# A change to a kernel

A Trainium2 kernel in Tile for eight cores. Each change is traced through the code before it is run; then its result is given, and at the end why.

## The inputs

From the reference program:

~~~python
D_MODEL = 1024
BATCH = 1
SEQ = 2048
DEPTH = 1
EXPAND = 2
D_MIX = EXPAND * D_MODEL
D_FOURIER = D_MIX // 2
D_GLA = D_MIX - D_FOURIER
N_FOURIER_GROUPS = 4
FOURIER_GROUP = D_FOURIER // N_FOURIER_GROUPS
N_GLA_HEADS = 4
D_GLA_KEY = D_GLA // 2
GLA_HEAD_K = D_GLA_KEY // N_GLA_HEADS
GLA_HEAD_V = D_GLA // N_GLA_HEADS
GATE_RANK = 16
GATE_LOGIT_NORMALIZER = 16.0
CHUNK = 64
EPS = 1e-6
SPLIT_SIZES = (D_FOURIER, D_FOURIER, D_GLA_KEY, D_GLA_KEY, D_GLA, D_GLA, GATE_RANK, GATE_RANK)
D_IN_PROJ = D_FOURIER * 2 + D_GLA_KEY * 2 + D_GLA * 2 + GATE_RANK * 2
kernel_name = "hymba_fnet_bigla_adaln_encoder"
_drawn_inputs = setup_float32
def setup_float32(seed: int = 0) -> dict:
    key = jax.random.key(0)
    ks = jax.random.split(key, 16)
    f32 = jnp.float32
    nrm = lambda k, shape, s: jax.random.normal(k, shape, f32) * s
    return {
        "x": nrm(ks[0], (BATCH, SEQ, D_MODEL), 1.0),
        "c": nrm(ks[1], (BATCH, D_MODEL), 1.0),
        "norm_g": 1.0 + nrm(ks[2], (DEPTH, D_MODEL), 0.02),
        "w_ada": nrm(ks[3], (DEPTH, D_MODEL, 3 * D_MODEL), D_MODEL ** -0.5),
        "b_ada": nrm(ks[4], (DEPTH, 3 * D_MODEL), 0.02),
        "w_in": nrm(ks[5], (DEPTH, D_MODEL, D_IN_PROJ), D_MODEL ** -0.5),
        "w_fmap": nrm(ks[6], (DEPTH, N_FOURIER_GROUPS, FOURIER_GROUP, FOURIER_GROUP), FOURIER_GROUP ** -0.5),
        "w_af": nrm(ks[7], (DEPTH, GATE_RANK, D_GLA_KEY), GATE_RANK ** -0.5),
        "b_af": nrm(ks[8], (DEPTH, D_GLA_KEY), 0.1),
        "w_ab": nrm(ks[9], (DEPTH, GATE_RANK, D_GLA_KEY), GATE_RANK ** -0.5),
        "b_ab": nrm(ks[10], (DEPTH, D_GLA_KEY), 0.1),
        "gla_norm_g": 1.0 + nrm(ks[11], (DEPTH, D_GLA), 0.02),
        "w_out": nrm(ks[12], (DEPTH, D_MIX, D_MODEL), D_MIX ** -0.5),
        "final_g": 1.0 + nrm(ks[13], (D_MODEL,), 0.02),
    }
def setup_float32(seed=0):
    import zlib
    import numpy as np
    out = dict(_drawn_inputs(seed))
    spreads = {}
    factors = {'norm_g': 3.886, 'b_af': 4.513, 'b_ab': 3.995, 'gla_norm_g': 8.0, 'final_g': 2.733}
    for name, (base, spread) in spreads.items():
        noise = np.random.default_rng([zlib.crc32(name.encode()), seed]).standard_normal(out[name].shape)
        drawn = base * np.exp(spread * noise) if base else spread * noise
        out[name] = __import__('jax').numpy.asarray(drawn.astype(out[name].dtype))
    for name, factor in factors.items():
        out[name] = (out[name] * factor).astype(out[name].dtype)
    return out
def setup_inputs():
    return {k: jnp.asarray(v).astype(jnp.bfloat16) for k, v in setup_float32(0).items()}
~~~

## The kernel

This version passes the check below. Lines that stand in the diff are not repeated here, as marked.

~~~python
import numpy as np
import ml_dtypes
import concourse.bass as bass
from concourse import mybir
from concourse.libnrt import PhysicalAddress
from concourse.replica_groups import get_dma_mask_from_physical, logical_to_physical_core_id
BF = mybir.dt.bfloat16
F32 = mybir.dt.float32
AF = mybir.ActivationFunctionType
OP = mybir.AluOpType
ALL = ("core_a", "core_b", "hbm")
EPS = 1e-6
def input_shard_spec():
    return {
        "x": (None, ALL, None),
        "w_ada": (None, None, ALL),
        "b_ada": (None, ALL),
        "w_fmap": (None, ("core_a", "core_b"), None, "hbm"),
    }
def _consts():
    l = np.arange(512, dtype=np.float64)
    m = np.arange(512, dtype=np.float64)
    ce = np.cos(2 * np.pi * np.outer(l, m) / 1024)
    co = np.cos(2 * np.pi * np.outer(l, 2 * m + 1) / 2048)
    se = np.sin(2 * np.pi * np.outer(l, m) / 1024)
    so = np.sin(2 * np.pi * np.outer(l + 1, 2 * m + 1) / 2048)
    dft = np.stack([ce, co, se, so])
    dft = dft.reshape(4, 4, 128, 512).transpose(2, 0, 1, 3).reshape(128, 8192)
    j = np.arange(256, dtype=np.float64)
    ang = 2 * np.pi * np.outer(j, j) / 256
    sc = 1.0 / np.sqrt(2048.0 * 256.0)
    cd = np.stack([np.cos(ang) * sc, np.sin(ang) * sc])
    cd = cd.reshape(2, 2, 128, 256).transpose(2, 0, 1, 3).reshape(128, 1024)
    s = np.arange(128)
    ident = np.eye(128)
    alt = np.where(np.arange(512) % 2 == 0, 1.0, -1.0)
    small = np.zeros((128, 128 + 512 + 1))
    small[:, :128] = ident
    small[0, 128:640] = alt
    small[:, 640] = alt[:128]
    mb = (s[:, None] > s[None, :]).astype(np.int16)
    bf = ml_dtypes.bfloat16
    return dft.astype(bf), cd.astype(bf), small.astype(bf), mb
def kernel(tc, ins, outs):
    nc = tc.nc
    dft_np, cd_np, small_np, mb_np = _consts()
    dft_d = nc.inline_tensor(dft_np, name="c_dft")
    cd_d = nc.inline_tensor(cd_np, name="c_cd")
    small_d = nc.inline_tensor(small_np, name="c_small")
    mb_d = nc.inline_tensor(mb_np, name="c_mb")
    V, S, T, G, Y = nc.vector, nc.scalar, nc.tensor, nc.gpsimd, nc.sync
    with (
        tc.sbuf_pool(name="sb", bufs=1) as sb,
        tc.sbuf_pool(name="wp", bufs=10) as wp,
# ... lines 55 to 65 stand in the diff
            chain.append(i)
            return i
        modall = sb.tile([128, 8, 3], F32, name="modall")
        urecv = sb.tile([128, 2, 8, 256], BF, name="urecv")
        srecv32 = sb.tile([128, 8, 130], F32, name="srecv")
        srecv = srecv32[:].bitcast(BF)
        sin = sb.tile([128, 8, 256], BF, name="sin")
        yf = sb.tile([128, 8, 256], BF, name="yf")
        recv = nc.dram_tensor("recv_d", [2, 8, 128, 1024], BF)
        with tc.collective(
            replica_groups=[list(range(8))],
# ... lines 77 to 110 stand in the diff
            rmask = sb.tile([128, 1024], BF, name="rmask")
            V.memset(rmask[:], 1.0)
            V.memset(rmask[:].rearrange("p (a b) -> p a b", b=64)[:, :, 0:1], 0.0)
            def wload(c0):
                t = wp.tile([128, 8, 256], BF, name="wpiece")
                load(t[:], wsrc[:, :, c0:c0 + 256])
                return t
            ca = sb.tile([128, 8], BF, name="ca")
            S.activation(ca[:], c_sb[:], AF.Silu)
            pm = ps.tile([128, 512], F32, name="mm")
            for m in range(3):
                for k in range(8):
                    T.matmul(pm[:, m:m + 1], lhsT=wada[:, k, m * 128:(m + 1) * 128], rhs=ca[:, k:k + 1],
                             start=(k == 0), stop=(k == 7))
            pv = ps.tile([128, 1024], BF, name="aux")
# ... lines 126 to 133 stand in the diff
            junk = sb.tile([128, 1024], BF, name="junk")
# ... lines 135 to 146 stand in the diff
                for kk in range(4):
                    k = half * 4 + kk
                    for t in range(2):
                        T.transpose(px[:, kk * 256 + t * 128: kk * 256 + (t + 1) * 128],
                                    xn[:, t, k * 128:(k + 1) * 128], ident)
                for kk in range(4):
                    k = half * 4 + kk
                    if kk % 2 == 0:
                        V.tensor_scalar(hT[:, k, :], px[:, kk * 256:(kk + 1) * 256], s1[:, k:k + 1],
                                        modv[:, k:k + 1], OP.mult, OP.add)
                    else:
                        S.activation(hT[:, k, :], px[:, kk * 256:(kk + 1) * 256], AF.Identity,
                                     bias=modv[:, k:k + 1], scale=s1[:, k:k + 1])
            def proj2(w):
                p = ps.tile([128, 512], F32, name="mm")
                for j in range(2):
# ... lines 163 to 168 stand in the diff
                T.matmul(pg[0:32, 0:256], lhsT=wg[:, k, :], rhs=hT[:, k, :], start=(k == 0), stop=(k == 7))
            gT = sb.tile([32, 256], BF, name="gT")
            S.copy(gT[:], pg[0:32, 0:256])
            negb = sb.tile([128, 8], F32, name="negb")
            V.tensor_scalar(negb[:], vec[:, 11:19], -1.0, None, OP.mult)
            sp = sb.tile([128, 2, 4, 256], F32, name="sp", tag="g_e")
            for d in range(2):
                for hp in range(2):
                    pl = ps.tile([128, 512], F32, name="mm")
                    for hh in range(2):
                        h = hp * 2 + hh
                        T.matmul(pl[:, hh * 256:(hh + 1) * 256], lhsT=waf[:, d, h * 128:(h + 1) * 128], rhs=gT[:],
                                 start=True, stop=True)
                    for hh in range(2):
                        h = hp * 2 + hh
                        S.activation(sp[:, d, h, :], pl[:, hh * 256:(hh + 1) * 256], AF.Softplus,
                                     bias=negb[:, d * 4 + h:d * 4 + h + 1], scale=-1.0)
            kq = {}
            for nm, c0 in (("k", 2560), ("q", 2048)):
                kq[nm] = sb.tile([128, 4, 256], BF, name=nm + "T")
            for i in range(2):
                p = proj2(wload(2560 + i * 256))
                V.tensor_copy(kq["k"][:, 2 * i:2 * i + 2, :].rearrange("p a b -> p (a b)"), p[:])
            usend = sb.tile([128, 8, 512], BF, name="usend", tag="g_c")
            for g in range(4):
                p = proj2(wload(g * 256))
                S.copy(usend[:, 2 * g, :], p[:])
                V.tensor_copy(usend[:, 2 * g + 1, :], usend[:, 2 * g, :])
            n = cc.remote_dma_broadcast_einops(
                urecv[:], usend[:].rearrange("p s (j t) -> p s j t", j=2),
                remote_sem=cc.sems[1], rearrange="R p S j t -> S p j R t")
            cc.wait_inc(cc.sems[1], n, acquire=[urecv[:]])
            C = sb.tile([128, 2, 4, 256], F32, name="C", tag="g_d")
            spf = sp[:].rearrange("p d h t -> p d (h t)")
            Cf = C[:].rearrange("p d h t -> p d (h t)")
# ... lines 204 to 215 stand in the diff
                S.activation(ep[:, d, :], D[:, d, :], AF.Exp, scale=1.0 / 16)
                S.activation(em[:, d, :], D[:, d, :], AF.Exp, scale=-1.0 / 16)
                V.tensor_tensor(ki[:, d, :], kq["k"][:].rearrange("p h t -> p (h t)"), ep[:, d, :], OP.mult)
                S.activation(sm["ref"][:, d, :], C64[:, d, :, ri], AF.Exp, scale=-1.0 / 16)
                S.activation(sm["ela"][:, d, :], C64[:, d, :, li], AF.Exp, scale=-1.0 / 16)
                S.activation(sm["elr"][:, d, :], D64[:, d, :, li], AF.Exp, scale=-1.0 / 16)
            def v5(t, d):
                return t[:, d, :].rearrange("p (h b e) -> p h b e", h=4, b=2)
            skd = sb.tile([128, 2, 16], F32, name="skd")
            skx = sb.tile([128, 2, 16], F32, name="skx")
            sqb = sb.tile([128, 2, 16], F32, name="sqb")
            sqc = sb.tile([128, 2, 16], F32, name="sqc")
            dblk = sb.tile([128, 2, 4, 2], F32, name="dblk")
            dcore = sb.tile([128, 2, 4], F32, name="dcore")
            for d in range(2):
                a, b = (0, 1) if d == 0 else (1, 0)
                ref, ela, elr = v5(sm["ref"], d), v5(sm["ela"], d), v5(sm["elr"], d)
                kd_, kx_, qb_, qc_ = v5(skd, d), v5(skx, d), v5(sqb, d), v5(sqc, d)
                V.tensor_tensor(kd_[:, :, :, a], elr[:, :, :, a], ela[:, :, :, b], OP.mult)
                V.tensor_copy(kd_[:, :, :, b], elr[:, :, :, b])
                V.tensor_tensor(kx_[:, :, :, a], elr[:, :, :, a], ref[:, :, :, b], OP.mult)
                V.memset(kx_[:, :, :, b], 1.0)
                V.tensor_copy(qb_[:, :, :, a], ref[:, :, :, a])
                V.tensor_tensor(qb_[:, :, :, b], ref[:, :, :, b], ela[:, :, :, a], OP.mult)
                V.tensor_tensor(dblk[:, d], ela[:, :, :, 0], ela[:, :, :, 1], OP.mult)
                V.tensor_tensor(dcore[:, d], dblk[:, d, :, 0], dblk[:, d, :, 1], OP.mult)
                V.tensor_copy(qc_[:, :, a, :], qb_[:, :, a, :])
                V.tensor_tensor(qc_[:, :, b, :], qb_[:, :, b, :],
                                dblk[:, d, :, a].unsqueeze(2).to_broadcast([128, 4, 2]), OP.mult)
            def bmul(eng, out, in_, sc):
# ... lines 246 to 264 stand in the diff
                pt = ps.tile([128, 1024], BF, name="aux")
                for h in range(4):
                    for b in range(2):
                        o = (h * 2 + b) * 128
                        T.transpose(pt[:, o:o + 128], kd[:, d, o:o + 128], ident)
                V.tensor_copy(kdT[:, d].rearrange("p h b c -> p (h b c)"), pt[:])
            dloc = sb.tile([128, 2, 4, 256], BF, name="dloc")
            ssend32 = sb.tile([128, 8, 130], F32, name="ssend", tag="g_h")
            ssend = ssend32[:].bitcast(BF)
            for h in range(4):
                for d in range(2):
                    pd = ps.tile([128, 512], F32, name="mm")
                    first, last = (0, 1) if d == 0 else (1, 0)
                    for b in (first, last):
                        T.matmul(pd[:, b * 256:(b + 1) * 256], lhsT=kdT[:, d, h, b, :], rhs=vt[:, h, b, :],
                                 start=True, stop=True)
                    S.copy(dloc[:, d, h, :], pd[:, first * 256:(first + 1) * 256])
                    V.scalar_tensor_tensor(
                        ssend[:, 2 * h:2 * h + 2, d * 128:(d + 1) * 128],
                        dloc[:, d, h, :].rearrange("p (s c) -> p s c", s=2),
                        dblk[:, d, h, last:last + 1],
                        pd[:, last * 256:(last + 1) * 256].rearrange("p (s c) -> p s c", s=2),
                        OP.mult, OP.add)
                sd = ssend32[:, 2 * h:2 * h + 2, 128:130]
                V.tensor_copy(sd, dcore[:, :, h].unsqueeze(1).to_broadcast([128, 2, 2]))
# ... lines 290 to 296 stand in the diff
                for d in range(2):
                    r = i if d == 0 else 7 - i
                    nx = r + 1 if d == 0 else r - 1
                    cs = slice(d * 128, (d + 1) * 128)
                    if i == 0:
                        V.tensor_copy(pre[:, nx, cs], srecv[:, r, cs])
                    else:
                        V.scalar_tensor_tensor(pre[:, nx, cs], pre[:, r, cs],
                                               srecv32[:, r, 128 + d:129 + d],
                                               srecv[:, r, cs], OP.mult, OP.add)
            n = cc.remote_dma_broadcast_einops(sin[:], pre[:], remote_sem=cc.sems[3],
                                               rearrange="R p S c -> S p R c")
            cc.wait_inc(cc.sems[3], n, acquire=[sin[:]])
            cd = sb.tile([128, 2, 2, 256], BF, name="cd")
            load(cd[:].rearrange("p a b c -> p (a b c)"), cd_d[:, :])
            wf = sb.tile([128, 2, 128], BF, name="wf")
            load(wf[:], ins["w_fmap"][0, 0].rearrange("(k p) d -> p k d", p=128))
            AB = sb.tile([128, 2, 2, 128], BF, name="AB")
            pab = ps.tile([128, 512], F32, name="mm")
            for a in range(2):
                for ct in range(2):
                    o = (a * 2 + ct) * 128
                    for jt in range(2):
                        T.matmul(pab[:, o:o + 128], lhsT=cd[:, a, jt, ct * 128:(ct + 1) * 128], rhs=wf[:, jt, :],
                                 start=(jt == 0), stop=(jt == 1))
            S.copy(AB[:].rearrange("p a b c -> p (a b c)"), pab[:])
            for i in range(2):
                p = proj2(wload(2048 + i * 256))
                S.mul(kq["q"][:, 2 * i:2 * i + 2, :].rearrange("p a b -> p (a b)"), p[:], 128.0 ** -0.5)
            dftm = sb.tile([128, 4, 4, 512], BF, name="dftm")
            dfv = dftm[:].rearrange("p a k n -> p (a k n)")
# ... lines 328 to 334 stand in the diff
            V.tensor_copy(ue[:, :, 0:1], U[:, :, 0:1])
            V.tensor_copy(ue[:, :, 1024:1025], U[:, :, 1024:1025])
            V.tensor_tensor(ue[:, :, 1:1024], U[:, :, 1:1024], U[:, :, 2047:1024:-1], OP.add)
            V.tensor_tensor(uo[:, :, 1:1024], U[:, :, 1:1024], U[:, :, 2047:1024:-1], OP.subtract)
            fold = sb.tile([128, 4, 2, 512], BF, name="fold", tag="g_c")
            V.tensor_tensor(fold[:, 0], ue[:, :, 0:512], ue[:, :, 1024:512:-1], OP.add)
            V.tensor_tensor(fold[:, 1], ue[:, :, 0:512], ue[:, :, 1024:512:-1], OP.subtract)
            V.tensor_tensor(fold[:, 2], uo[:, :, 0:512], uo[:, :, 1024:512:-1], OP.subtract)
            V.tensor_tensor(fold[:, 3, :, 0:511], uo[:, :, 1:512], uo[:, :, 1023:512:-1], OP.add)
            V.tensor_copy(fold[:, 3, :, 511:512], uo[:, :, 512:513])
            PQ = sb.tile([128, 4, 512], BF, name="PQ", tag="g_g")
            pq_e = sb.tile([1, 128], BF, name="pq_e")
            for f in range(4):
                p = ps.tile([128, 512], F32, name="mm")
                for lt in range(4):
                    for jt in range(2):
                        T.matmul(p[:, lt * 128:(lt + 1) * 128], lhsT=fold[:, f, jt, lt * 128:(lt + 1) * 128],
                                 rhs=AB[:, 0 if f < 2 else 1, jt, :], start=(jt == 0), stop=(jt == 1))
                S.copy(PQ[:, f, :], p[:])
            pe_ = ps.tile([128, 512], F32, name="aux")
            for jt in range(2):
                T.matmul(pe_[0:1, 0:128], lhsT=ue[:, jt, 512:513], rhs=AB[:, 0, jt, :], start=(jt == 0), stop=(jt == 1))
            S.copy(pq_e[:], pe_[0:1, 0:128])
            dps = []
            for f in (2, 0, 3, 1):
                p = ps.tile([128, 512], F32, name="mm")
                for lt in range(4):
                    T.matmul(p[:], lhsT=PQ[:, f, lt * 128:(lt + 1) * 128], rhs=dftm[:, f, lt, :],
                             start=(lt == 0), stop=(lt == 3 and f != 0))
                if f == 0:
                    T.matmul(p[:], lhsT=pq_e[:], rhs=small[0:1, 128:640], start=False, stop=True)
                dps.append(p)
            px_ = ps.tile([128, 512], F32, name="aux")
            for lt in range(4):
                T.matmul(px_[:, 0:1], lhsT=PQ[:, 0, lt * 128:(lt + 1) * 128], rhs=small[:, 640:641],
                         start=(lt == 0), stop=False)
            T.matmul(px_[:, 0:1], lhsT=pq_e[:], rhs=ones[0:1, 0:1], start=False, stop=True)
            sev, cev, sod, cod = dps
            sevs = sb.tile([128, 512], F32, name="sevs")
# ... lines 374 to 380 stand in the diff
            V.tensor_tensor(ysend[:, 1:1024:2], cod[:], sods[:], OP.subtract)
            V.tensor_tensor(ysend[:, 2047:1024:-2], cod[:], sods[:], OP.add)
            n = cc.remote_dma_broadcast_einops(yf[:], ysend[:].rearrange("p (s t) -> p s t", s=8),
                                               remote_sem=cc.sems[4], rearrange="R p S t -> S p R t")
            cc.wait_inc(cc.sems[4], n, acquire=[yf[:]])
            for d in range(2):
                V.tensor_tensor(qi[:, d, :], kq["q"][:].rearrange("p h t -> p (h t)"), em[:, d, :], OP.mult)
                bmul(V, kx[:, d, :], ki[:, d, :], skx[:, d, :])
            sT = sb.tile([128, 4, 2, 128], BF, name="sT")
            for h in range(4):
                pf = ps.tile([128, 2, 2, 128], F32, name="aux")
                for d in range(2):
                    a = 0 if d == 0 else 1
                    for b in range(2):
                        o = h * 256 + b * 128
                        for c in range(2):
                            kk = ki if c == a else kx
                            T.matmul(pf[:, d, b, c * 64:(c + 1) * 64], lhsT=kk[:, d, o:o + 128],
                                     rhs=qi[:, d, o + c * 64:o + (c + 1) * 64], start=True, stop=True)
                S.copy(sT[:, h], pf[:, 0])
                V.copy_predicated(sT[:, h], mb[:].unsqueeze(1).to_broadcast([128, 2, 128]), pf[:, 1])
            for d in range(2):
# ... lines 403 to 425 stand in the diff
                p = ps.tile([128, 512], F32, name="aux")
                for j in range(4):
                    k = hf * 4 + j
# ... lines 429 to 482 stand in the diff
                    base = arm.logical - rank
                    dst = logical_to_physical_core_id(base)
                    pa = PhysicalAddress.from_phys(dst)
                    cc.remote_dma(recv[t, rank], fin[:, t, :], remote_sem=cc.sems[5 + t], pid=pa.pnc,
                                  routing_id=pa.rid, dma_engine_mask=get_dma_mask_from_physical(int(arm), dst))
                    if rank == 0:
                        tot = sum(bin(get_dma_mask_from_physical(logical_to_physical_core_id(base + r), dst)).count("1")
                                  for r in range(8))
                        cc.wait_inc(cc.sems[5 + t], tot, acquire=[recv[t]])
                        Y.dma_start(out=ov[t], in_=recv[t])
~~~

## The check

Each version is built for the chip and then run in the instruction-level simulator with its race detector on. The run must end, and the outputs must be finite and agree with the reference within bounds. A version can fail by a data race, a semaphore race, a deadlock, NaN or inf, wrong values, a read of memory that it has not written, or a refusal by the build. The simulator fills memory that was never written with NaN and refuses most reads of bytes that still belong to an earlier tile. Tile gives a tile its slot at its first write; tiles of one tag take their slots in the order in which the code first writes them, while other ready work may be reordered; a deadlock over slots is found when the kernel is built. The race detector takes semaphore waits and drains, with what follows from them, as order. Queue order serves between TensorE's matmuls and transposes, except in the row-tile case below; on another engine it does not order a compute instruction's write after an earlier compute instruction's read, whatever the distance. It also counts as data races, when nothing orders them, two engines on one PSUM bank and 32-partition quadrant, reads included; two matmuls from different row tiles of one tiling mode into one bank and quadrant; and two Pool instructions in which different Q7 cores both read or both write the same 16 partitions, the cores being counted from each operand's start partition. A wait on an engine's compute instruction covers its earlier compute instructions. Most reads of SBUF or PSUM bytes last written under another tensor's name are refused, padding included.

## Change 1, to the kernel above

~~~diff
--- before.py
+++ after.py
@@ -55,11 +55,12 @@
         tc.psum_pool(name="ps", bufs=4) as ps,
     ):
         chain = []
+        gate_on = []
         def load(out, in_, eng=Y, depth=2):
             i = eng.dma_start(out=out, in_=in_)
-            if len(chain) >= depth:
+            if len(chain) >= depth or gate_on:
                 tc.add_manual_dep(
-                    i.ins, chain[-depth].ins.name,
+                    i.ins, (gate_on.pop() if gate_on else chain[-depth]).ins.name,
                     mybir.DependencyInfo(mybir.DependencyClass.Sync, mybir.DependencyReason.DATA),
                     reason="throttle",
                 )
@@ -77,34 +78,35 @@
             shared_outs=[modall[:], urecv[:], srecv32[:], sin[:], yf[:], recv[:, :, :, :]],
             sems=7,
         ) as cc:
+            warm = sb.tile([128, 1], F32, name="warm")
+            V.memset(warm[:], 0.0)
             c_sb = sb.tile([128, 8], BF, name="c_sb")
             S.dma_start(out=c_sb[:], in_=ins["c"][:, :].rearrange("o (p k) -> (o p) k", k=8))
             wada = sb.tile([128, 8, 384], BF, name="wada", tag="g_b")
             Y.dma_start(out=wada[:], in_=ins["w_ada"][0].rearrange("(p k) n -> p k n", k=8))
+            S.activation(warm[:], warm[:], AF.Silu)
             vrow = sb.tile([27, 128], BF, name="vrow")
+            small = sb.tile([128, 641], BF, name="small")
+            S.dma_start(out=small[:], in_=small_d[:, :])
             S.dma_start(out=vrow[0:8, :], in_=ins["norm_g"][0].rearrange("(k p) -> k p", p=128))
             S.dma_start(out=vrow[8:11, :], in_=ins["b_ada"][0].rearrange("(k p) -> k p", p=128))
-            small = sb.tile([128, 641], BF, name="small")
-            S.dma_start(out=small[:], in_=small_d[:, :])
             x_sb = sb.tile([128, 2, 1024], BF, name="x_sb")
-            Y.dma_start(out=x_sb[:], in_=ins["x"][0].rearrange("(t p) d -> p t d", p=128))
-            S.dma_start(out=vrow[11:15, :], in_=ins["b_af"][0].rearrange("(k p) -> k p", p=128))
-            S.dma_start(out=vrow[15:19, :], in_=ins["b_ab"][0].rearrange("(k p) -> k p", p=128))
-            S.dma_start(out=vrow[19:27, :], in_=ins["gla_norm_g"][0].rearrange("(k p) -> k p", p=128))
+            for t in range(2):
+                Y.dma_start(out=x_sb[:, t, :], in_=ins["x"][0, t * 128:(t + 1) * 128, :])
+            G.dma_start(out=vrow[11:15, :], in_=ins["b_af"][0].rearrange("(k p) -> k p", p=128))
+            G.dma_start(out=vrow[15:19, :], in_=ins["b_ab"][0].rearrange("(k p) -> k p", p=128))
+            G.dma_start(out=vrow[19:27, :], in_=ins["gla_norm_g"][0].rearrange("(k p) -> k p", p=128))
             wg = sb.tile([128, 8, 32], BF, name="wg")
             wsrc = ins["w_in"][0].rearrange("(k p) n -> p k n", p=128)
-            S.dma_start(out=wg[:], in_=wsrc[:, :, 5120:5152])
+            Y.dma_start(out=wg[:], in_=wsrc[:, :, 5120:5152])
             waf = sb.tile([32, 2, 512], BF, name="waf")
             V.memset(waf[:], 0.0)
-            S.dma_start(out=waf[0:16, 0, :], in_=ins["w_af"][0])
-            S.dma_start(out=waf[16:32, 1, :], in_=ins["w_ab"][0])
+            Y.dma_start(out=waf[0:16, 0, :], in_=ins["w_af"][0])
+            Y.dma_start(out=waf[16:32, 1, :], in_=ins["w_ab"][0])
             mb = sb.tile([128, 128], mybir.dt.int16, name="mb")
-            S.dma_start(out=mb[:], in_=mb_d[:, :])
-            epst = sb.tile([128, 1], F32, name="epst")
-            V.memset(epst[:], EPS)
-            def rsqrt(out, in_, n):
-                S.activation(out, in_, AF.Ln, bias=epst[:], scale=1.0 / n)
-                S.activation(out, out, AF.Exp, scale=-0.5)
+            Y.dma_start(out=mb[:], in_=mb_d[:, :])
+            def rsqrt_sum(out, in_, add):
+                G.tensor_scalar(out, in_, add, -0.5, OP.add, OP.pow)
             ident = small[:, 0:128]
             ones = sb.tile([128, 128], BF, name="ones")
             V.memset(ones[:], 1.0)
@@ -126,8 +128,13 @@
             T.transpose(pv[:, 0:27], vrow[:, :], small[0:27, 0:27])
             vec = sb.tile([128, 27], F32, name="vec")
             V.tensor_copy(vec[:], pv[:, 0:27])
+            ng32 = sb.tile([128, 8], F32, name="ng32")
+            V.tensor_scalar(ng32[:], vec[:, 0:8], 32.0, None, OP.mult)
+            gg16 = sb.tile([128, 8], F32, name="gg16")
+            V.tensor_scalar(gg16[:], vec[:, 19:27], 16.0, None, OP.mult)
             mod = sb.tile([128, 3], F32, name="mod")
-            V.tensor_tensor(mod[:], pm[:, 0:3], vec[:, 8:11], OP.add)
+            mod_i = V.tensor_tensor(mod[:], pm[:, 0:3], vec[:, 8:11], OP.add)
+            gate_on.append(mod_i)
             n = cc.remote_dma_broadcast_einops(modall[:], mod[:], remote_sem=cc.sems[0], repeat="R p c -> S p R c")
             cc.wait_inc(cc.sems[0], n, acquire=[modall[:]])
             modv = modall[:].rearrange("p a b -> p (a b)")
@@ -135,12 +142,15 @@
             ssx = sb.tile([128, 2], F32, name="ssx")
             rsx = sb.tile([128, 2], F32, name="rsx")
             xn = sb.tile([128, 2, 1024], BF, name="xn", tag="g_a")
+            junk2 = sb.tile([128, 1024], BF, name="junk2", tag="g_l")
+            S.activation(junk[:], x_sb[:, 0, :], AF.Square, accum_out=ssx[:, 0:1])
+            V.scalar_tensor_tensor(junk2[:], x_sb[:, 1, :], 1.0, x_sb[:, 1, :], OP.mult, OP.mult,
+                                   accum_out=ssx[:, 1:2])
             for t in range(2):
-                S.activation(junk[:], x_sb[:, t, :], AF.Square, accum_out=ssx[:, t:t + 1])
-                rsqrt(rsx[:, t:t + 1], ssx[:, t:t + 1], 1024)
+                rsqrt_sum(rsx[:, t:t + 1], ssx[:, t:t + 1], 1024 * EPS)
                 V.tensor_scalar(xn[:, t, :], x_sb[:, t, :], rsx[:, t:t + 1], None, OP.mult)
             s1 = sb.tile([128, 8], F32, name="s1")
-            V.scalar_tensor_tensor(s1[:], modv[:, 8:16], 1.0, vec[:, 0:8], OP.add, OP.mult)
+            V.scalar_tensor_tensor(s1[:], modv[:, 8:16], 1.0, ng32[:], OP.add, OP.mult)
             hT = sb.tile([128, 8, 256], BF, name="hT")
             for half in range(2):
                 px = ps.tile([128, 1024], BF, name="aux")
@@ -163,6 +173,13 @@
                     for k in range(8):
                         T.matmul(p[:, j * 256:(j + 1) * 256], lhsT=w[:, k, j * 128:(j + 1) * 128],
                                  rhs=hT[:, k, :], start=(k == 0), stop=(k == 7))
+                return p
+            def natural(w):
+                p = ps.tile([128, 512], F32, name="mm")
+                for b in range(2):
+                    for k in range(8):
+                        T.matmul(p[:, b * 256:(b + 1) * 256], lhsT=hT[:, k, b * 128:(b + 1) * 128], rhs=w[:, k, :],
+                                 start=(k == 0), stop=(k == 7))
                 return p
             pg = ps.tile([128, 512], F32, name="mm")
             for k in range(8):
@@ -204,12 +221,12 @@
             V.tensor_tensor_scan(Cf[:, 0, :], rmask[:], spf[:, 0, :], 0.0, OP.mult, OP.add)
             V.tensor_tensor_scan(Cf[:, 1, ::-1], rmask[:], spf[:, 1, ::-1], 0.0, OP.mult, OP.add)
             C64 = Cf.rearrange("p d (n c) -> p d n c", c=64)
-            D = sb.tile([128, 2, 1024], F32, name="D", tag="g_e")
+            D = sb.tile([128, 2, 1024], F32, name="D", tag="g_m")
             D64 = D[:].rearrange("p d (n c) -> p d n c", c=64)
             em = sb.tile([128, 2, 1024], BF, name="em", tag="g_f")
             ep = sb.tile([128, 2, 1024], BF, name="ep", tag="g_a")
-            qi = sb.tile([128, 2, 1024], BF, name="qi", tag="g_n")
-            ki = sb.tile([128, 2, 1024], BF, name="ki", tag="g_o")
+            qi = sb.tile([128, 2, 1024], BF, name="qi")
+            ki = sb.tile([128, 2, 1024], BF, name="ki")
             sm = {k: sb.tile([128, 2, 16], F32, name="sm_" + k) for k in ("ref", "elr", "ela")}
             for d, (ri, li) in enumerate(((32, 63), (31, 0))):
                 V.tensor_tensor(D64[:, d], C64[:, d], C64[:, d, :, ri:ri + 1].to_broadcast([128, 16, 64]), OP.subtract)
@@ -246,19 +263,14 @@
                 eng.tensor_tensor(out.rearrange("p (n c) -> p n c", c=64), in_.rearrange("p (n c) -> p n c", c=64),
                                   sc.unsqueeze(2).to_broadcast([128, 16, 64]), OP.mult)
             kd = sb.tile([128, 2, 1024], BF, name="kd", tag="g_b")
-            kx = sb.tile([128, 2, 1024], BF, name="kx", tag="g_a")
-            qb = sb.tile([128, 2, 1024], BF, name="qb", tag="g_h")
-            qc = sb.tile([128, 2, 1024], BF, name="qc", tag="g_i")
+            kx = sb.tile([128, 2, 1024], BF, name="kx")
+            qb = sb.tile([128, 2, 1024], BF, name="qb")
+            qc = sb.tile([128, 2, 1024], BF, name="qc")
             for d in range(2):
                 bmul(V, kd[:, d, :], ki[:, d, :], skd[:, d, :])
             vt = sb.tile([128, 4, 2, 256], BF, name="vt")
             for h in range(4):
-                w = wload(3072 + h * 256)
-                p = ps.tile([128, 512], F32, name="mm")
-                for b in range(2):
-                    for k in range(8):
-                        T.matmul(p[:, b * 256:(b + 1) * 256], lhsT=hT[:, k, b * 128:(b + 1) * 128], rhs=w[:, k, :],
-                                 start=(k == 0), stop=(k == 7))
+                p = natural(wload(3072 + h * 256))
                 S.copy(vt[:, h].rearrange("p b c -> p (b c)"), p[:])
             kdT = sb.tile([128, 2, 4, 2, 128], BF, name="kdT", tag="g_g")
             for d in range(2):
@@ -290,7 +302,7 @@
             n = cc.remote_dma_broadcast_einops(srecv32[:], ssend32[:], remote_sem=cc.sems[2],
                                                rearrange="R p S c -> S p R c")
             cc.wait_inc(cc.sems[2], n, acquire=[srecv32[:]])
-            pre = sb.tile([128, 8, 256], BF, name="pre", tag="g_i")
+            pre = sb.tile([128, 8, 256], BF, name="pre", tag="g_h")
             V.memset(pre[:, 0, 0:128], 0.0)
             V.memset(pre[:, 7, 128:256], 0.0)
             for i in range(7):
@@ -328,7 +340,7 @@
             for i in range(4):
                 load(dfv[:, i * 2048:(i + 1) * 2048], dft_d[:, i * 2048:(i + 1) * 2048])
             U = urecv[:].rearrange("p j r t -> p j (r t)")
-            ue = sb.tile([128, 2, 1026], BF, name="ue", tag="g_k")
+            ue = sb.tile([128, 2, 1026], BF, name="ue")
             uo = sb.tile([128, 2, 1026], BF, name="uo", tag="g_l")
             V.memset(uo[:, :, 0:1], 0.0)
             V.memset(uo[:, :, 1024:1025], 0.0)
@@ -374,7 +386,7 @@
             sods = sb.tile([128, 512], F32, name="sods")
             S.copy(sevs[:], sev[:])
             S.copy(sods[:], sod[:])
-            ysend = sb.tile([128, 2048], BF, name="ysend", tag="g_m")
+            ysend = sb.tile([128, 2048], BF, name="ysend")
             V.tensor_copy(ysend[:, 1024:1025], px_[:, 0:1])
             V.tensor_tensor(ysend[:, 0:1024:2], cev[:], sevs[:], OP.subtract)
             V.tensor_tensor(ysend[:, 2046:1024:-2], cev[:, 1:512], sevs[:, 1:512], OP.add)
@@ -403,23 +415,13 @@
                 bmul(V, qb[:, d, :], qi[:, d, :], sqb[:, d, :])
                 bmul(V, qc[:, d, :], qi[:, d, :], sqc[:, d, :])
             zr = sb.tile([128, 2, 8, 256], BF, name="zr", tag="g_e")
-            zs, rg = zr[:, 0], zr[:, 1]
+            zs, rg = zr[:, 0], zr[:, 1].rearrange("p a b -> p (a b)").rearrange("p (u h v) -> p u h v", u=2, h=4)
             for i in range(4):
                 p = proj2(wload(1024 + i * 256))
                 S.activation(zs[:, 2 * i:2 * i + 2, :].rearrange("p a b -> p (a b)"), p[:], AF.Silu)
-            for i in range(4):
-                p = proj2(wload(4096 + i * 256))
-                S.activation(rg[:, 2 * i:2 * i + 2, :].rearrange("p a b -> p (a b)"), p[:], AF.Silu)
-                for j in (2 * i, 2 * i + 1):
-                    V.tensor_scalar(rg[:, j, :], rg[:, j, :], vec[:, 19 + j:20 + j], None, OP.mult)
-            fg = sb.tile([128, 1024], BF, name="fg")
-            load(fg[:], ins["final_g"][:].rearrange("(o d) -> o d", o=1).to_broadcast([128, 1024]))
-            wosrc = ins["w_out"][0].rearrange("(k p) n -> p k n", p=128)
-            wo = []
-            for i in range(8):
-                w = wp.tile([128, 2, 1024], BF, name="wpiece")
-                load(w[:], wosrc[:, 2 * i:2 * i + 2, :])
-                wo += [w[:, 0, :], w[:, 1, :]]
+            for h in range(4):
+                p = natural(wload(4096 + h * 256))
+                S.activation(rg[:, :, h, :], p[:].rearrange("p (u v) -> p u v", u=2), AF.Silu)
             gb = sb.tile([128, 1024], BF, name="gb")
             dg = sb.tile([128, 8, 128], BF, name="dg")
             for hf in range(2):
@@ -429,54 +431,73 @@
                     V.tensor_scalar(dg[:, k, :], ident, modv[:, 16 + k:17 + k], None, OP.mult)
                     T.matmul(p[:, j * 128:(j + 1) * 128], lhsT=ones[:], rhs=dg[:, k, :], start=True, stop=True)
                 S.copy(gb[:, hf * 512:(hf + 1) * 512], p[:])
-            yg = sb.tile([128, 8, 256], BF, name="yg", tag="g_l")
-            sq = sb.tile([128, 4, 512], BF, name="sq", tag="g_o")
-            rs = sb.tile([128, 4, 256], F32, name="rs", tag="g_n")
-            tg = sb.tile([128, 4, 2, 256], BF, name="tg", tag="g_f")
-            for h in range(4):
-                po = ps.tile([128, 2, 256], F32, name="aux")
-                for vh in range(2):
-                    cs = slice(vh * 128, (vh + 1) * 128)
-                    T.matmul(po[:, vh, :], lhsT=sin[:, 2 * h + vh, 0:128], rhs=qc[:, 0, h * 256:(h + 1) * 256],
-                             start=True, stop=False)
-                    T.matmul(po[:, vh, :], lhsT=sin[:, 2 * h + vh, 128:256], rhs=qc[:, 1, h * 256:(h + 1) * 256],
-                             start=False, stop=False)
-                    for b in range(2):
-                        T.matmul(po[:, vh, b * 128:(b + 1) * 128], lhsT=vt[:, h, b, cs], rhs=sT[:, h, b, :],
-                                 start=False, stop=False)
-                    T.matmul(po[:, vh, 128:256], lhsT=dloc[:, 0, h, cs], rhs=qb[:, 0, h * 256 + 128:h * 256 + 256],
-                             start=False, stop=False)
-                    T.matmul(po[:, vh, 0:128], lhsT=dloc[:, 1, h, cs], rhs=qb[:, 1, h * 256:h * 256 + 128],
-                             start=False, stop=True)
-                S.activation(sq[:, h, :], po[:].rearrange("p a b -> p (a b)"), AF.Square)
-                pss = ps.tile([128, 512], F32, name="mm")
-                for vh in range(2):
-                    T.matmul(pss[:, 0:256], lhsT=ones[:], rhs=sq[:, h, vh * 256:(vh + 1) * 256],
-                             start=(vh == 0), stop=(vh == 1))
-                rsqrt(rs[:, h, :], pss[:, 0:256], 256)
-                V.tensor_tensor(tg[:, h], rg[:, 2 * h:2 * h + 2, :], rs[:, h, :].unsqueeze(1).to_broadcast([128, 2, 256]),
+            fg = sb.tile([128, 1024], BF, name="fg")
+            load(fg[:], ins["final_g"][:].rearrange("(o d) -> o d", o=1).to_broadcast([128, 1024]))
+            V.tensor_scalar(fg[:], fg[:], 32.0, None, OP.mult)
+            wosrc = ins["w_out"][0].rearrange("(k p) n -> p k n", p=128)
+            wo = []
+            for i in range(8):
+                w = wp.tile([128, 2, 1024], BF, name="wpiece")
+                load(w[:], wosrc[:, 2 * i:2 * i + 2, :])
+                for j in range(2):
+                    (V if j else G).tensor_tensor(w[:, j, :], w[:, j, :], gb[:], OP.mult)
+                wo += [w[:, 0, :], w[:, 1, :]]
+            yy = sb.tile([128, 2, 8, 256], BF, name="yy", tag="g_m")
+            yz, yg = yy[:, 0], yy[:, 1]
+            yn = sb.tile([128, 2, 4, 256], BF, name="yn", tag="g_f")
+            gs = sb.tile([128, 2, 4], F32, name="gs")
+            gr = sb.tile([128, 2, 4], F32, name="gr")
+            for b in range(2):
+                bs = slice(b * 128, (b + 1) * 128)
+                V.tensor_tensor(yz[:, :, bs], yf[:, :, bs], zs[:, :, bs], OP.mult)
+                pos = []
+                for hp in range(2):
+                    po = ps.tile([128, 2, 256], F32, name="aux")
+                    pos.append(po)
+                    for hh in range(2):
+                        h = hp * 2 + hh
+                        ks = slice(h * 256 + b * 128, h * 256 + (b + 1) * 128)
+                        T.matmul(po[:, hh, :], lhsT=sT[:, h, b, :], rhs=vt[:, h, b, :], start=True, stop=False)
+                        d = 1 - b
+                        T.matmul(po[:, hh, :], lhsT=qb[:, d, ks], rhs=dloc[:, d, h, :], start=False, stop=False)
+                        for d in range(2):
+                            T.matmul(po[:, hh, :], lhsT=qc[:, d, ks],
+                                     rhs=sin[:, 2 * h:2 * h + 2, d * 128:(d + 1) * 128],
+                                     start=False, stop=(d == 1))
+                        S.activation(junk[:, 0:256], po[:, hh, :], AF.Square, accum_out=gs[:, b, h:h + 1])
+                rsqrt_sum(gr[:, b, :], gs[:, b, :], 256 * EPS)
+                for h in range(4):
+                    V.scalar_tensor_tensor(yn[:, b, h, :], pos[h // 2][:, h % 2, :], gr[:, b, h:h + 1], rg[:, b, h, :],
+                                           OP.mult, OP.mult)
+                pt = ps.tile([128, 8, 128], BF, name="aux")
+                for i in range(8):
+                    T.transpose(pt[:, i, :], yn[:, b, i // 2, (i % 2) * 128:(i % 2 + 1) * 128], ident)
+                V.tensor_tensor(yg[:, 0:4, bs], pt[:, 0:4, :], gg16[:, 0:4].unsqueeze(2).to_broadcast([128, 4, 128]),
                                 OP.mult)
-                V.tensor_tensor(yg[:, 2 * h:2 * h + 2, :], po[:], tg[:, h], OP.mult)
-            yz = sb.tile([128, 8, 256], BF, name="yz", tag="g_k")
-            V.tensor_tensor(yz[:], yf[:], zs, OP.mult)
-            fin = sb.tile([128, 2, 1024], BF, name="fin", tag="g_m")
-            ft = sb.tile([128, 2, 1024], F32, name="ft", tag="g_d")
+                for i in range(4, 8):
+                    S.activation(yg[:, i, bs], pt[:, i, :], AF.Copy, scale=gg16[:, i:i + 1])
+            fo = sb.tile([128, 4, 1024], BF, name="fo", tag="g_d")
+            fin = fo[:, 0:2, :]
+            g0 = sb.tile([128, 2, 512], F32, name="g0", tag="g_c")
             fs = sb.tile([128, 2, 2], F32, name="fs")
             fr = sb.tile([128, 2], F32, name="fr")
             for t in range(2):
+                bs = slice(t * 128, (t + 1) * 128)
+                pp = [ps.tile([128, 512], F32, name="mm") for _ in range(2)]
                 for hf in range(2):
-                    po = ps.tile([128, 512], F32, name="mm")
-                    cs = slice(hf * 512, (hf + 1) * 512)
-                    for k in range(16):
-                        src = yz[:, k, :] if k < 8 else yg[:, k - 8, :]
-                        T.matmul(po[:], lhsT=src[:, t * 128:(t + 1) * 128], rhs=wo[k][:, cs],
-                                 start=(k == 0), stop=(k == 15))
-                    V.tensor_tensor(ft[:, t, cs], po[:], gb[:, cs], OP.mult)
-                    V.tensor_tensor(ft[:, t, cs], ft[:, t, cs], x_sb[:, t, cs], OP.add)
-                    S.activation(junk[:, 0:512], ft[:, t, cs], AF.Square, accum_out=fs[:, t, hf:hf + 1])
-                V.tensor_tensor(fr[:, t:t + 1], fs[:, t, 0:1], fs[:, t, 1:2], OP.add)
-                rsqrt(fr[:, t:t + 1], fr[:, t:t + 1], 1024)
-                V.scalar_tensor_tensor(fin[:, t, :], ft[:, t, :], fr[:, t:t + 1], fg[:], OP.mult, OP.mult)
+                    T.matmul(pp[hf][:], lhsT=ident, rhs=x_sb[:, t, hf * 512:(hf + 1) * 512], start=True, stop=False)
+                for src, k0 in ((yz, 0), (yg, 8)):
+                    for hf in range(2):
+                        for k in range(8):
+                            T.matmul(pp[hf][:], lhsT=src[:, k, bs], rhs=wo[k0 + k][:, hf * 512:(hf + 1) * 512],
+                                     start=False, stop=(k0 + k == 15))
+                S.activation(junk[:, 0:512], pp[0][:], AF.Square, accum_out=fs[:, t, 0:1])
+                V.tensor_tensor(g0[:, t, :], pp[0][:], fg[:, 0:512], OP.mult)
+                V.tensor_scalar(fs[:, t, 0:1], fs[:, t, 0:1], 1024 * EPS, None, OP.add)
+                S.activation(junk[:, 512:1024], pp[1][:], AF.Square, accum_out=fs[:, t, 1:2])
+                rsqrt_sum(fr[:, t:t + 1], fs[:, t, 1:2], fs[:, t, 0:1])
+                S.activation(fin[:, t, 0:512], g0[:, t, :], AF.Copy, scale=fr[:, t:t + 1])
+                V.scalar_tensor_tensor(fin[:, t, 512:1024], pp[1][:], fr[:, t:t + 1], fg[:, 512:1024], OP.mult, OP.mult)
                 ov = outs[0][0].rearrange("(r u p) d -> u r p d", u=2, p=128)
                 for arm in tc.SwitchCoreId([mybir.EngineType.Pool, mybir.EngineType.SP], n=128):
                     rank = arm.logical % 8
~~~

### Trace

**Step 1. The hunks in order.**
1. `load` gains `gate_on`: one load may wait on another instruction.
2. `warm` is new. The `x` load is split in two, DMAs move between the S, Y and G queues, and `epst` and `rsqrt` give way to `rsqrt_sum` on G.
3. `ng32` and `gg16` are new; `mod_i` goes into `gate_on`.
4. `junk2` is new under tag `g_l`; a V instruction gains `accum_out`; `s1` uses `ng32`.
5. Helper `natural` is new.
6. `D` moves from `g_e` to `g_m`; `qi` and `ki` lose their tags.
7. `kx`, `qb` and `qc` lose their tags; `vt` uses `natural`.
8. `pre` moves from `g_i` to `g_h`.
9. `ue` loses `g_k`.
10. `ysend` loses `g_m`.
11. `rg` becomes token-major; the `fg` and `wo` loads move later.
12. The tail is rewritten: `wo` is scaled by `gb`, and `yy`, `yn`, `gs`, `gr`, `fo`, `g0` and `pp` are new.

**Step 2. Does the gate make a cycle?** `mod_i` is appended before any call of `load`; the first is in `wload(2560)`. With `chain` empty, `gate_on.pop()` gives `mod_i`. The second load finds `gate_on` empty and one chain entry, so it gets no edge; the third uses `chain[-2]`. `mod_i` needs `pm` and `vec`, which come from `wada`, `c_sb`, `vrow` and `small`, all direct DMAs. No edge returns to a weight load, so no loop forms.

**Step 3. Early reads.** `V.memset(warm[:], 0.0)` precedes the in-place Silu. The rows of `vrow` are 0:8, 8:11, 11:15, 15:19 and 19:27, which fill all 27 before the transpose. `x_sb[:, t, :]` takes rows `t * 128:(t + 1) * 128`, the same layout as before. `epst` has no remaining user.

**Step 4. Norm scales.** `rsqrt_sum` gives (sum + n·EPS)^-0.5, smaller by sqrt(n) than the old value. For `x`, sqrt(1024) is 32, restored by `ng32`. For the heads sqrt(256) is 16, restored by `gg16`. At the end `fg` is multiplied by 32. In the final call the scalar `fs[:, t, 0:1]` already has 1024·EPS added. The scales agree. All G operands here are SBUF tiles, so the ban on PSUM for GpSimd is kept. The Trainium skill does not say how `accum_out` of `scalar_tensor_tensor` combines elements, so that stays a risk.

**Step 5. The head outputs.** Take `b = 0`, `h = 0`: `sT[:, 0, 0, :]` against `vt[:, 0, 0, :]` gives tokens by 256 values. Then `d = 1 - b` is 1, matching the old `dloc[:, 1]` term for tokens 0:128. At `b = 1`, `d` is 0, matching the other old term. `sin[:, 2 * h:2 * h + 2, d * 128:(d + 1) * 128]` gives 2 × 128 = 256 columns in value order. At `h = 3` the slots are 6:8, the last two.

Does the `start=True` for `hh = 1` spoil `hh = 0` in the same bank? The Trainium skill's PSUM page says it clears bits and keeps data. The `hh = 0` group has finished by then, so nothing is added to it later.

**Step 6. PSUM slots and shared banks.** Each `b` takes two `pos` tiles and one `pt` from `aux`, three of four. Each `t` takes two `mm` tiles. S and V both read `pos`, `pt` and `pp[0]`, but each pair works within one tensor, and Tile orders same-bank accesses of two engines there. V never takes two PSUM tensors: `yn` reads `pos` and the SBUF view `rg`.

**Step 7. Layout into the projection.** `rg[:, :, h, :]` is [128, 2, 256], equal to `p` viewed as (u v). Transpose `i` takes `yn[:, b, i // 2, ...]`; `i = 7` is head 3, upper half. It lands in `yg[:, 7]`, scaled by `gg16[:, 7:8]`, and meets `wo[15]`. `yz[:, k, bs]` and `yg[:, k, bs]` for `t` are written by `b = t`. `gb` varies only along output columns, so scaling `wo` equals scaling the product. The identity matmul adds `x_sb`.

**Step 8. Tag reuse.** `g_m` holds `D`, then `yy`; `D` dies after the exponentials. `g_d` holds `C`, then `fo`; only `fo[:, 0:2]` is written and read. `g_h` holds `ssend`, then `pre`, which itself needs the exchange of `ssend`. `g_c` ends with `g0` after `fold`. No tile is first written while waiting on its own later reader.

**Step 9. Does the pool still fit?** `kx`, `qb` and `ysend` take 4096 bytes each as separate tags, and `g_m` grows from 4096 to 8192: about 16 KiB more. The tag follows `name`, as `aux` and `wpiece` show. In bytes per partition, rounded to 32:
- Collective outputs: 96 + 8192 + 4160 + 4096 + 4096 = 20640.
- `warm`, `c_sb` 64; `g_b` 6144; `vrow` 256; `small` 1312; `x_sb` 4096; `wg` 512; `waf` 2048; `mb`, `ones` 512; `rmask` 2048: running total 37632.
- `ca` 32; `vec` 128; `ng32`, `gg16`, `mod` 96; `junk` 2048; `ssx`, `rsx` 64; `g_a` 4096; `g_l` 4128; `s1` 32; `hT` 4096; `gT` 512; `negb` 32: 52896.
- `g_e` 8192; `kT`, `qT` 4096; `g_c`, `g_d`, `g_m` 24576; `g_f` 4096; `qi`, `ki` 8192: 102048.
- `sm` 384; the four `s*` factors 512; `dblk`, `dcore` 96; `kx`, `qb`, `qc` 12288; `vt`, `g_g`, `dloc` 12288; `g_h` 4160: 131776.
- `cd`, `wf`, `AB` 3584; `dftm` 16384; `ue` 4128; `pq_e` 256; `sevs`, `sods` 4096; `ysend` 4096; `sT` 2048: 166368.
- `gb`, `dg`, `fg` 6144; `gs`, `gr`, `fs`, `fr` 128: 172640.
- `wp`, ten slots of 4096: 40960, total 213600.

**Step 10. Against the limit.** The Trainium skill's SBUF page gives 224 KiB less 16 KiB of descriptor scratch, about 208 KiB, or 212992 bytes. The total is 608 over. Is the excess only rounding? The padding comes to 266 bytes (`small` 30, `warm` 28, `uo` and `ue` 24 each, and others), leaving 213334, still 342 over. The earlier version, roughly 16 KiB smaller, fits. Partial tiles such as `pq_e` give no relief, since their bytes are reserved on every partition.

**Step 11. Weighing.** Ordering, tags and arithmetic closed. The space sum does not: it exceeds the limit slightly, on every schedule, before any run. The margin is small and the page's limit is approximate; the V `accum_out` is the second risk. The forecast is that the build refuses for lack of SBUF space.

Verdict before the run: the build refuses it (chance of passing: 25 in 100).

### Result

The version was refused by the build.

~~~text
AssertionError: tensor_scalar on nc.gpsimd: op0=add and op1=pow must each be one of bypass, add, subtract, mult, max, min, is_equal, is_gt, is_ge, is_le, is_lt, the Pool engine's TENSOR_SCALAR op set (neuron-cc: NCC_IXCG966 "Instruction engine check failed (Pool)"; a bit-vector op pair is a Vector-engine-only form there, NCC_IBIR766). not_equal and the bit-vector ops run on nc.vector.tensor_scalar; divide, pow, mod and abs_max on neither engine's tensor_scalar
~~~

## Trying a fix

The message refuses `tensor_scalar` on `nc.gpsimd` with op0=add and op1=pow: pow is not in the Pool engine's set, and the message bars it from `nc.vector.tensor_scalar` as well. The one printed source is `G.tensor_scalar(out, in_, add, -0.5, OP.add, OP.pow)`, which change 1 put in place of the Ln and Exp pair. Its three callers fill `rsx`, `gr` and `fr`, so no caller escapes it. Moving the line to V would not cure it. A repair must supply (in_ + add)^-0.5 with `add` as a number in two calls and as the column `fs[:, t, 0:1]` in the third. An add on V takes both kinds, and exp(-0.5·ln(y)) on S gives the power. Mending the helper covers every caller and keeps the factors 32 and 16.

~~~diff
--- before.py
+++ after.py
@@ -107,5 +107,7 @@
             Y.dma_start(out=mb[:], in_=mb_d[:, :])
             def rsqrt_sum(out, in_, add):
-                G.tensor_scalar(out, in_, add, -0.5, OP.add, OP.pow)
+                V.tensor_scalar(out, in_, add, None, OP.add)
+                S.activation(out, out, AF.Ln)
+                S.activation(out, out, AF.Exp, scale=-0.5)
             ident = small[:, 0:128]
             ones = sb.tile([128, 128], BF, name="ones")
~~~

No pow remains, and the sum is positive, so Ln is defined and Exp returns the same factor in the float32 tiles. Tile orders the three steps, and the patch adds no tile. The larger risk was hidden: steps 9 and 10 count 213600 bytes against 212992, and the instruction was refused before space could be judged. If that limit is exact, the build refuses again. The V `accum_out` also remains untried, so the chance is about even. Chance of passing: 52 in 100.

The patched version was refused by the build.

~~~text
ValueError: Not enough space for pool "wp" with 40 kb per partition, max_allocated=0 in MemoryType.SB. There was 39.25 kb per partition left
Pool allocated at kernel.py:54
~~~

### A second try, on top of the first

The run shows that the pow refusal is gone and that a fault it hid now shows. Pool `wp` wants 40 kb, ten `wpiece` slots of 4096 bytes, and only 39.25 kb are left, so 0.75 kb, 768 bytes, are missing. Steps 9 and 10 foresaw this shortage and put it at 608. Change 1 set it off by growing `g_m` for `yy` and giving `kx`, `qb` and `ysend` slots of their own. A repair must free 768 bytes or more. Tag `g_b` keeps 6144 bytes for `wada` and then `kd`, whose last readers are the transposes into `kdT`. `ysend` is first written long after those and needs 4096 bytes, so it fits there, and nothing later takes that slot.

~~~diff
--- before.py
+++ after.py
@@ -389,5 +389,5 @@
             S.copy(sevs[:], sev[:])
             S.copy(sods[:], sod[:])
-            ysend = sb.tile([128, 2048], BF, name="ysend")
+            ysend = sb.tile([128, 2048], BF, name="ysend", tag="g_b")
             V.tensor_copy(ysend[:, 1024:1025], px_[:, 0:1])
             V.tensor_tensor(ysend[:, 0:1024:2], cev[:], sevs[:], OP.subtract)
~~~

The patch frees 4096 bytes against the missing 768, which leaves about 3.25 kb spare. `ysend` waits only for the transposes of `kd`, and those need nothing from the Fourier exchange, so no slot cycle forms. Its five writes cover all 2048 columns, so the broadcast reads no bytes of `kd`. The remaining risks were hidden until now: the V `accum_out`, the scaling on G, and races or bounds that only the simulator can show. Chance of passing: 77 in 100.

The patched version passed the check.

The run confirms that the two patches together build and pass, though not on a chip. They cure both faults for the check. The power returns to `AF.Ln` and `AF.Exp` on `S`, and `ysend` gives up its own slot; tag `g_m`, its place before change 1, would be another place by the code. `g_m` grew for `D` as well as `yy`: `D` alone needs 8192 bytes.

## Why change 1 failed

Each op of a Pool `tensor_scalar` must be in that instruction's op set, wherever its operands lie; the rule comes from the first message. Before change 1, `rsqrt` ran on `S`.

The second rule is that all SBUF pools share the space of a partition, so `sb` and the slots of `wp` must fit together. It comes from the second message and the SBUF page. Tags shared by `kx`, `qb` and `ysend`, and a smaller `g_m`, kept the total down.

On a chip. The build refuses this version, so no program exists and nothing reaches a chip.

The trace in hindsight. The verdict, a refusal, was right, but for a cause that was only second in line. Step 11 decided it, and its "Ordering, tags and arithmetic closed" claimed too much: step 4 tested where the G operands lie, never the ops against the engine, and the op check refused the build first.

The space forecast of steps 9 to 11 was borne out once the op was gone: the build refused pool `wp`. The numbers recount: 213600 padded, 608 over 212992; 266 bytes of padding, 342 over without it. The message shows 768 missing, which is 160 more than the 608, and nothing shows where these lie. The patched version counts 4096 less, 209504. Its pass also settles the `accum_out` doubt of step 4 for the check.

To carry over. When a change moves arithmetic to a Pool `tensor_scalar`, check op0 and op1 each against that instruction's op set, as well as the memories of the operands. Do this before adding up space, and then add up the space all the same: the first refusal can hide a second.
